# A change to a kernel

A Trainium2 kernel in Tile. Each change is traced through the code before it is run; then its result is given, and at the end why.

## The inputs

From the reference program:

~~~python
D_MODEL = 1024
BATCH = 1
SEQ = 256
DEPTH = 2
BLOCK = 128
A_WIDTH = D_MODEL // 2
A_HEAD_DIM = 64
A_HEADS = A_WIDTH // A_HEAD_DIM
A_KV_HEADS = A_HEADS // 4
WINDOW = 128
B_WIDTH = D_MODEL - A_WIDTH
SSM_GROUP = 16
SSM_GROUPS = B_WIDTH // SSM_GROUP
SSM_STATE = 64
DT_MIN = 0.001
DT_MAX = 0.1
C_WIDTH = D_MODEL
C_HEADS = A_HEADS
C_HEAD_DIM = C_WIDTH // C_HEADS
C_KV_HEADS = C_HEADS // 4
IDX_HEADS = 8
IDX_DIM = 64
TOPK_MAX = 256
NUM_BUCKETS = 32
REL_MAX_DIST = 1024
EPS = 1e-6
NEG_INF = -1e30
EVEN_SPLITS = (A_WIDTH, A_KV_HEADS * A_HEAD_DIM, A_KV_HEADS * A_HEAD_DIM, A_WIDTH, B_WIDTH, B_WIDTH)
ODD_SPLITS = (C_WIDTH, C_KV_HEADS * C_HEAD_DIM, C_KV_HEADS * C_HEAD_DIM, C_WIDTH,
              IDX_HEADS * IDX_DIM, IDX_DIM, IDX_HEADS)
N_EVEN = (DEPTH + 1) // 2
N_ODD = DEPTH // 2
GRID_W = 64
CTX_LEN = 256
N_MIXERS = 2
N_ATTN_LAYERS = (DEPTH + 1) // 2
N_SSM_LAYERS = DEPTH // 2
HEAD_DIM = 64
N_HEADS = D_MODEL // HEAD_DIM
N_KV_HEADS = N_HEADS // 4
def setup_inputs(seed=0):
    out = dict(first_inputs(seed))
    for name, value in second_inputs(seed + 1).items():
        if name != "x":
            out[name + "_2"] = value
    return out
def setup_inputs(seed=0):
    import zlib
    import numpy as np
    out = dict(_drawn_inputs(seed))
    spreads = {}
    factors = {'norm_g': 2.772,
     'ev_q_norm_g': 8.0,
     'ev_k_norm_g': 8.0,
     'ev_sinks': 4.818,
     'ev_ssm_log_dt': 3.976,
     'ev_ssm_a_re': 200.0,
     'ev_ssm_a_im': 4.087,
     'ev_ssm_b_re': 5.222,
     'ev_ssm_b_im': 5.128,
     'ev_ssm_c_re': 5.246,
     'ev_ssm_c_im': 5.494,
     'ev_glu_b': 8.0,
     'od_q_norm_g': 8.0,
     'od_k_norm_g': 8.0,
     'ada_b_2': 3.453,
     'norm_mix_g_2': 2.819,
     'norm_ffn_g_2': 2.704,
     'attn_sinks_2': 64.0,
     'ssm_conv_b_2': 64.0,
     'ssm_D_2': 120.782,
     'ssm_norm_g_2': 23.52}
    for name, (base, spread) in spreads.items():
        noise = np.random.default_rng([zlib.crc32(name.encode()), seed]).standard_normal(out[name].shape)
        drawn = base * np.exp(spread * noise) if base else spread * noise
        out[name] = __import__('jax').numpy.asarray(drawn.astype(out[name].dtype))
    for name, factor in factors.items():
        out[name] = (out[name] * factor).astype(out[name].dtype)
    return out
~~~

## The kernel

This version passes the check below. Parts that the changes do not touch are left out, as marked.

~~~python
import math
from contextlib import ExitStack
import numpy as np
import concourse.bass as bass
import concourse.tile as tile
from concourse import mybir
F32 = mybir.dt.float32
F32R = mybir.dt.float32r
BF16 = mybir.dt.bfloat16
AF = mybir.ActivationFunctionType
ALU = mybir.AluOpType
AX = mybir.AxisListType
# ... lines 13 to 21 left out
LQ = (0, 0, 0)
# ... lines 23 to 35 left out
POF = 'cd'
# ... lines 37 to 43 left out
WX = (3, 2)
# ... lines 45 to 82 left out
def build(tc, A):
    nc = tc.nc
    T, V, S, G, SY = nc.tensor, nc.vector, nc.scalar, nc.gpsimd, nc.sync
    es = ExitStack()
    PS = bass.MemoryType.PSUM
    def D(name):
        return A[name]
    def dram(a, off, ap):
        return bass.AP(tensor=a.tensor, offset=a.offset + off, ap=ap)
    def pool(name, bufs=1, space=None, right=False):
# ... lines 93 to 107 left out
        def tile(self, shape, dtype, tag, name=None):
            return self.p.tile(shape, dtype, tag=tag, bufs=self.bufs[tag], name=name or "pm")
    psx = Banks("psx", {"d": 2, "m": 2})
# ... lines 111 to 113 left out
    def mm(out, l, r, start, stop, mark=None):
        i = T.matmul(out, l, r, start=start, stop=stop)
        if mark is not None:
            marks.setdefault(mark, i.ins)
# ... lines 118 to 120 left out
    for m in range(2):
        t = res.tile([128, 1024], F32, name=f"x{m}")
        SY.dma_start(t, D("x")[0, m * 128:(m + 1) * 128, :])
        xt.append(t)
    misc = con.tile([128, 548], F32, name="misc")
    SY.dma_start(misc, D("c_misc"))
    ident = misc[:, 0:128]
# ... lines 128 to 133 left out
    flip = misc[:, 420:548]
    class Weights:
        def __init__(self, name, raw, hl, eng, stack):
# ... lines 137 to 142 left out
            self.on_pool = 0
# ... lines 144 to 150 left out
        def load(self, parts, a, b):
# ... lines 152 to 155 left out
            with tc.high_priority(offset=WPRI):
                S.activation(h[:, :n], raw[:, :n], AF.Copy)
                (G if self.on_pool > 0 else V).tensor_tensor(l[:, :n], raw[:, :n], h[:, :n].bitcast(F32), op=ALU.subtract)
            self.on_pool -= 1
            return (h[:, :n].rearrange("p (a b) -> p a b", a=a),
                    l[:, :n].rearrange("p (a b) -> p a b", a=a))
    def cols(a, ncols, n0, k0=0, kt=8):
        return [(lambda t: t, dram(a, k0 * 128 * ncols + n0, [[ncols, 128], [128 * ncols, kt], [1, 128]]))]
    cst = ExitStack()
    wx = Weights("x", *WX, SY, es)
    wc = Weights("c", *WC, SY, cst)
# ... lines 167 to 170 left out
    SY.dma_start(gn_r, dram(D("norm_g"), 0, [[128, 16], [1, 128]]))
    for c in range(3):
        wx.ahead.append(wx.fetch(cols(D("ev_w_in"), 2304, 1280 + c * 128), 8, 128))
    ident_b = con.tile([128, 128], BF16, name="ident_b")
    V.tensor_copy(ident_b, ident)
    flip_b = con.tile([128, 128], BF16, name="flip_b")
    V.tensor_copy(flip_b, flip)
# ... lines 178 to 183 left out
    def rows(tile_, r0, name, nrow):
        a = D(name)
        SY.dma_start(tile_[r0:r0 + nrow, :], dram(a, 0, [[128, nrow], [1, 128]]))
    pp = psc.tile([128, 512], F32, tag="m", name="pp")
    T.transpose(pp[:, 0:16], gn_r, ident[:16, :16])
# ... lines 189 to 192 left out
    g_q, g_k, g_oq, g_ok = par[:, 76:77], par[:, 77:78], par[:, 78:79], par[:, 79:80]
    conv_b = par[:, 80:112]
    conv_w = par[:, 128:224]
    def w_plain(a, ncols):
        def src(k0, nk, n0, n):
            return [(lambda t: t, dram(a, k0 * 128 * ncols + n0, [[ncols, 128], [128 * ncols, nk], [1, n]]))]
        return src
    def tok_step(pt, wh, wl, ks, n, actk, kt):
        for mset in ((0,), (1,)) if ks[-1] == kt - 1 else ((0, 1),):
            for k in ks:
                ah, al = actk(k)
                for m in mset:
                    sl = slice(m * 128, (m + 1) * 128)
                    mm(pt[m][:, :n], ah[:, sl], wh[:, k - ks[0]], k == 0, False)
                    mm(pt[m][:, :n], al[:, sl], wh[:, k - ks[0]], False, False)
            for k in ks:
                ah, al = actk(k)
                for m in mset:
                    sl = slice(m * 128, (m + 1) * 128)
                    mm(pt[m][:, :n], ah[:, sl], wl[:, k - ks[0]], False, k == kt - 1)
    def dense_tok(w, src, actk, kt, chunks, evac, ps, tags="ddd"):
        for ci, (n0, n) in enumerate(chunks):
            pt = [ps.tile([128, 512], F32, tag=tags[ci], name=f"pd{ps.k}{m}") for m in range(2)]
            kstep = 1024 // n
            for k0 in range(0, kt, kstep):
                ks = range(k0, min(k0 + kstep, kt))
                wh, wl = w.load(src(k0, len(ks), n0, n), len(ks), n)
                tok_step(pt, wh, wl, ks, n, actk, kt)
            for m in range(2):
                evac(ci, m, pt[m][:, :n], n0)
    def dense_whole(w, src, actk, kt, chunks, evac, ps):
        for ci, (n0, n) in enumerate(chunks):
            pt = [ps.tile([128, 512], F32, tag="d", name=f"pd{ps.k}{m}") for m in range(2)]
            kstep = 1024 // n
            for k0 in range(0, kt, kstep):
                nk = min(kstep, kt - k0)
                raw = w.fetch(src(k0, nk, n0, n), nk, n)[:, :nk * n].rearrange("p (a b) -> p a b", a=nk)
                for k in range(k0, k0 + nk):
                    for m in range(2):
                        mm(pt[m][:, :n], actk(k)[:, m * 128:(m + 1) * 128], raw[:, k - k0], k == 0, k == kt - 1)
            for m in range(2):
                evac(ci, m, pt[m][:, :n], n0)
    def feat_tile(w, parts, actk, kt, out, mark=None):
        feat_tiles(w, parts, kt, [(actk, out)], mark)
    def feat_tiles(w, parts, kt, uses, mark=None):
        wh, wl = w.load(parts, kt, 128)
        for k in range(kt):
# ... lines 240 to 243 left out
        for k in range(kt):
            for i, (actk, out) in enumerate(uses):
                mm(out, wl[:, k], actk(k)[0], False, k == kt - 1 and i == len(uses) - 1)
# ... lines 247 to 254 left out
    def square_sum(key, m, n0, xs, junk):
        if n0 == 0:
            sums[key, m] = (wk.tile([128, 4], F32, tag=f"sq{key}{m}", name="sums"), 0)
        s, j = sums[key, m]
        S.activation(junk[:, :xs.shape[1]], xs, AF.Square, accum_out=s[:, j:j + 1])
# ... lines 260 to 271 left out
    def norm_T(src, a_col, b_col, key, ps, whole=False):
# ... lines 273 to 280 left out
        for kp in range(4):
            p = ps.tile([128, 2, 2, 128], F32, tag="m", name="pnt" + ps.k)
            for a in range(2):
                for m in range(2):
                    k = 2 * kp + a
                    T.transpose(p[:, a, m, :], xn[:, m, k * 128:(k + 1) * 128], ident)
            pv = p.rearrange("p a m t -> p a (m t)")
            if b_col is None:
                for a in range(2):
                    k = 2 * kp + a
                    S.activation(H[:, k], pv[:, a], AF.Identity, scale=a_col[:, k:k + 1])
                    V.scalar_tensor_tensor(L[:, k], pv[:, a], a_col[:, k:k + 1], H[:, k].bitcast(F32),
                                           op0=ALU.mult, op1=ALU.subtract)
            else:
                t = xn[:, :, 256 * kp:256 * kp + 256]
                for a in range(2):
                    k = 2 * kp + a
                    if kp % 2:
                        S.activation(t[:, a], pv[:, a], AF.Identity, scale=a_col[:, k:k + 1], bias=b_col[:, k:k + 1])
# ... lines 300 to 307 left out
    def split(h, l, t):
        S.activation(h, t, AF.Copy)
        V.tensor_tensor(l, t, h.bitcast(F32), op=ALU.subtract)
    A_row = con.tile([128, 64], F32, name="A_row")
    def late_params():
        rp = cx.tile([128, 512], F32, tag="ntc", name="rp")
        pa_r, pb_r, a_diag = rp[:, 0:128], rp[0:96, 128:256], rp[0:64, 256:320]
        a_log, a_pos = rp[0:64, 320:321], rp[0:64, 321:323]
        V.memset(pa_r, 0.0)
        for r0, name, n in ((16, "norm_mix_g_2", 16), (32, "norm_ffn_g_2", 16),
                            (48, "ev_glu_b", 8), (56, "ev_ssm_d", 4), (60, "ssm_norm_g_2", 16),
                            (80, "ssm_conv_b_2", 32)):
            rows(pa_r, r0, name, n)
        for r, name, n in ((76, "ev_q_norm_g", 64), (77, "ev_k_norm_g", 64), (78, "od_q_norm_g", 128),
                           (79, "od_k_norm_g", 128)):
            SY.dma_start(pa_r[r:r + 1, :], dram(D(name), 0, [[0, 1], [0, 128 // n], [1, n]]))
        rows(pb_r, 0, "ssm_conv_w_2", 96)
        pp = psx.tile([128, 512], F32, tag="m")
        T.transpose(pp[:, 0:128], pa_r, ident)
        T.transpose(pp[:, 128:224], pb_r, ident[:96, :96])
        V.tensor_copy(par[:, 16:224], pp[:, 16:224])
        for lo, hi in ((60, 76), (80, 112), (128, 224)):
            V.tensor_scalar(par[:, lo:hi], pp[:, lo:hi], 0.5, None, op0=ALU.mult)
        SY.dma_start(a_log, dram(D("ssm_A_log_2"), 0, [[1, 64], [1, 1]]))
        G.tensor_tensor(a_pos[:, 0:1], ebase[0:64, 0:1], a_log, op=ALU.pow)
        V.tensor_scalar(a_log, a_log, -e_del, 1.0, op0=ALU.mult, op1=ALU.add)
        V.scalar_tensor_tensor(a_pos[:, 1:2], a_pos[:, 0:1], -1.0, a_log, op0=ALU.mult, op1=ALU.mult)
        V.tensor_scalar(a_diag, ident[0:64, 0:64], a_pos[:, 1:2], None, op0=ALU.mult)
        pp = psx.tile([128, 512], F32, tag="m", name="pp")
        mm(pp[:, 0:64], m_le[0:64, 127:128].to_broadcast([64, 128]), a_diag, True, True)
        V.tensor_copy(A_row, pp[:, 0:64])
    def bias_tables():
        t = cx.tile([128, 2048], F32, tag="cfh", name="btab")
        oh, rb, vec = t[0:33, 0:766], t[0:33, 768:776], t[0:8, 776:1542].rearrange("p (i n) -> p i n", i=2)
        SY.dma_start(oh, D("c_oh"))
        SY.dma_start(rb[0:32], D("rel_bias"))
        V.memset(rb[32:33], 1.0)
        sc = scr.tile([2, 8, 383], F32, name="bscr")
        for i in range(2):
            pv = psx.tile([128, 512], F32, tag="m", name="pbv")
            mm(pv[0:8, 0:383], rb, oh[:, i * 383:(i + 1) * 383], True, True)
            V.tensor_copy(vec[:, i], pv[0:8, 0:383])
            SY.dma_start(sc[i], vec[:, i])
        return sc
    def load_bias(t, sc, i, h0=0):
        for dst, off, n in ((t[:, :, 0:256], 0, 256), (t[:, :, 256:384], 128, 128)):
            SY.dma_start(dst, dram(sc, (i * 8 + h0) * 383 + off, [[1, 128], [383, t.shape[1]], [1, n]]))
    def head_norm(p, psrc, nh, dh, out_view, key):
        sq = p.tile([128, 512], F32, tag="th")
        n = nh * dh
        S.activation(sq[:, :n], psrc, AF.Square)
        ss = p.tile([128, 8], F32, tag="hss" + key, bufs=2)
        V.tensor_reduce(ss[:, :nh], sq[:, :n].rearrange("p (h d) -> p h d", h=nh), axis=AX.X, op=ALU.add)
        r = rstd(ss[:, :nh], dh, nh, "h" + key)
        V.tensor_tensor(out_view, psrc.rearrange("p (h d) -> p h d", h=nh),
                        r[:, :, None].to_broadcast([128, nh, dh]), op=ALU.mult)
    def gate_feat(p, dst, srcs, actk):
        for c2 in range(len(srcs) // 2):
            pg = psx.tile([128, 2, 256], F32, tag="d", name="pg")
            for c in range(2):
                feat_tile(wx, srcs[2 * c2 + c], actk, 8, pg[:, c])
            th = p.tile([128, 2, 256], F32, tag="th")
            S.activation(th, pg, AF.Tanh, scale=0.5)
            V.scalar_tensor_tensor(dst[:, 2 * c2:2 * c2 + 2].rearrange("p a b -> p (a b)"),
                                   th.rearrange("p a b -> p (a b)"), 1.0,
                                   pg.rearrange("p a b -> p (a b)"), op0=ALU.add, op1=ALU.mult)
    def even_layer(hook):
        with ExitStack() as st:
            p = st.enter_context(pool("ev"))
            w_in = D("ev_w_in")
            NW = 2304
            actk = norm_T(xt, g_norm[:, 0:8], None, "x", psx)
            wx.on_pool = LP[0]
            uT = p.tile([128, 4, 256], F32, name="uT")
            QT = p.tile([128, 4, 256], F32, name="QT")
            KT = p.tile([128, 256], F32, name="KT")
            Vt = p.tile([128, 2, 128], F32, name="Vt")
            sgb = p.tile([128, 4, 256], F32, name="sgb")
            sga = p.tile([128, 4, 256], F32, name="sga")
            at = st.enter_context(pool("evat"))
# ... lines 388 to 400 left out
            SY.dma_start(ld, dram(D("ev_ssm_log_dt"), 0, [[2, 16], [1, 2]]))
# ... lines 402 to 404 left out
            for i, s in enumerate(("re", "im")):
                SY.dma_start(braw[:, i], dram(D("ev_ssm_b_" + s), 0, [[16, 128], [2048, 16], [1, 16]]))
                SY.dma_start(craw[:, i], dram(D("ev_ssm_c_" + s), 0, [[64, 128], [8192, 4], [1, 64]]))
# ... lines 408 to 414 left out
            T.transpose(pt[:, 0:32], pr, ident[:32, :32])
            T.transpose(pt[:, 32:48], ldx.rearrange("p a b -> p (a b)"), ident[:16, :16])
# ... lines 417 to 429 left out
            V.tensor_tensor(th_l, turn, th_h.bitcast(F32), op=ALU.subtract)
# ... lines 431 to 434 left out
            def wrap(dst):
                V.tensor_scalar(kk, dst, MAGIC, -MAGIC, op0=ALU.add, op1=ALU.add)
                V.tensor_tensor(dst, dst, kk, op=ALU.subtract)
# ... lines 438 to 444 left out
            for i in range(2):
                S.activation(tr[:, i], fr[:, i], AF.Sin, scale=(-6.283185, 6.283185)[i])
# ... lines 447 to 453 left out
            V.reciprocal(rden, rden)
# ... lines 455 to 460 left out
            V.tensor_tensor(f_im, f_im, tmp, op=ALU.subtract)
# ... lines 462 to 465 left out
            bt = p.tile([128, 16, 16], F32, tag="th", name="bt")
# ... lines 467 to 470 left out
            V.tensor_tensor(bb[:, 0], bb[:, 0], bt, op=ALU.subtract)
# ... lines 472 to 475 left out
            for i in range(2):
                for e in range(2):
                    V.tensor_scalar(bd[:, :, e], bb[:, i], par64[:, e:e + 1], None, op0=ALU.mult)
                pt = psx.tile([128, 4, 128], F32, tag="m", name="pbt")
                for j in range(4):
                    T.transpose(pt[:, j], bd[:, 4 * j:4 * j + 4].rearrange("p i e h -> p (i e h)"), ident)
                S.activation(BT[:, i], pt, AF.Copy)
                cd = bd.rearrange("p i e h -> p (i e h)").rearrange("p (j e q) -> p j e q", j=4, e=2)
                for e in range(2):
                    V.tensor_scalar(cd[:, :, e], craw[:, i], par16[:, e:e + 1], None, op0=ALU.mult)
                pt = psx.tile([128, 4, 128], F32, tag="m", name="pct")
                for j in range(4):
                    T.transpose(pt[:, j], cd[:, j].rearrange("p e q -> p (e q)"), ident)
                S.activation(CT[:, i], pt, AF.Copy)
            st0.close()
            for c2 in range(2):
                pu = psx.tile([128, 2, 256], F32, tag="d", name="pu")
# ... lines 493 to 507 stand in the diff
                for jj in range(2):
                    ct, sn = (tabs[:, jj, z_] for z_ in range(2))
                    x1 = xp1
                    i4 = slice(4 * q + 2 * jj, 4 * q + 2 * jj + 2)
                    def hi(z):
                        return z[:, i4, 16:32][:, :, :, None].to_broadcast([128, 2, 16, 16])
                    def lo(z):
                        return z[:, i4, 0:16][:, :, None, :].to_broadcast([128, 2, 16, 16])
                    G.tensor_tensor(ct, hi(cos_), lo(cos_), op=ALU.mult)
                    G.tensor_tensor(x1, hi(sin_), lo(sin_), op=ALU.mult)
                    G.tensor_tensor(ct, ct, x1, op=ALU.subtract)
                    G.tensor_tensor(sn, hi(sin_), lo(cos_), op=ALU.mult)
                    G.tensor_tensor(x1, hi(cos_), lo(sin_), op=ALU.mult)
                    G.tensor_tensor(sn, sn, x1, op=ALU.add)
                    for j in range(2 * jj, 2 * jj + 2):
# ... lines 523 to 532 left out
                        G.tensor_tensor(m1[:, 0], m1[:, 0], m2[:, 1], op=ALU.subtract)
# ... lines 534 to 536 left out
                            V.tensor_tensor_scan(m1[:, ri], mg, m1[:, ri], 0.0, op0=ALU.mult, op1=ALU.add)
                        V.tensor_tensor(m2, m1, sb, op=ALU.mult)
                        for ri in range(2):
                            V.scalar_tensor_tensor(m1[:, ri], m1[:, ri], (1.0, -1.0)[ri], cb[:, ri],
                                                   op0=ALU.mult, op1=ALU.mult)
                        o = py[32 * j:32 * j + 32, 0:256]
                        cs = slice(32 * j, 32 * j + 32)
                        mm(o, CT[:, 0, q, cs], m1[:, 0], True, False)
                        mm(o, CT[:, 1, q, cs], m1[:, 1], False, False)
                        mm(o, CT[:, 0, q, cs], m2[:, 1], False, False)
                        mm(o, CT[:, 1, q, cs], m2[:, 0], False, True)
                y = uT[:, q]
                y2 = xw.tile([128, 256], F32, tag="ntx", name="y2")
                V.scalar_tensor_tensor(y, y, ssm_d[:, q:q + 1], py[:, 0:256], op0=ALU.mult, op1=ALU.add)
                S.activation(y2, y, AF.Square)
                V.tensor_scalar(y2, y2, 0.044715, 1.0, op0=ALU.mult, op1=ALU.add)
# ... lines 553 to 621 stand in the diff
            glL = at.tile([128, 4, 256], F32R, tag="Tt", bufs=2, name="glL")
            for q in range(4):
                split(glH[:, q], glL[:, q], uT[:, q])
            glu_w = D("ev_glu_w")
            hb = p.tile([128, 4], F32, name="hb")
            V.tensor_scalar(hb, glu_b[:, 4:8], 0.5, None, op0=ALU.mult)
            for c in range(4):
                pg = psx.tile([128, 2, 256], F32, tag="d", name="pglu")
                wh, wl = wx.load([(lambda t, z=z: t[:, 4 * z:4 * z + 4], dram(
                    glu_w, z * 512 + c * 128, [[1024, 128], [128 * 1024, 4], [1, 128]])) for z in range(2)], 8, 128)
                for z in range(2):
                    for k in range(4):
                        mm(pg[:, z], wh[:, 4 * z + k], glH[:, k], k == 0, False, f"glu{c}")
                        mm(pg[:, z], wh[:, 4 * z + k], glL[:, k], False, False)
                        mm(pg[:, z], wl[:, 4 * z + k], glH[:, k], False, k == 3)
                tv_ = p.tile([128, 2, 256], F32, tag="th", name="tv_")
                th, v = tv_[:, 0], tv_[:, 1]
                S.activation(th, pg[:, 1], AF.Tanh, scale=0.25, bias=hb[:, c:c + 1])
                V.tensor_scalar(v, pg[:, 0], 0.5, glu_b[:, c:c + 1], op0=ALU.mult, op1=ALU.add)
                V.scalar_tensor_tensor(v, th, 1.0, v, op0=ALU.add, op1=ALU.mult)
                V.scalar_tensor_tensor(v, v, 0.25, sgb[:, c], op0=ALU.mult, op1=ALU.mult)
                split(yH[:, 4 + c], yL[:, 4 + c], v)
            ssm.close()
            w_out = D("ev_w_out")
            def wo_src(k0, nk, n0, n):
                if k0 >= 4:
                    return w_plain(w_out, 1024)(k0, nk, n0, n)
                return [((lambda t, a=a: t[a * 64:(a + 1) * 64]),
                         dram(w_out, (a * 256 + k0 * 64) * 1024 + n0, [[1024, 64], [64 * 1024, nk], [1, n]]))
                        for a in range(2)]
            dense_tok(wx, wo_src, lambda k: (yH[:, k], yL[:, k]), 8, OUTC, add_x, psx, EVTAG)
            return sc_b
    def add_x(ci, m, ps_, n0):
        xs = xt[m][:, n0:n0 + ps_.shape[1]]
        V.tensor_tensor(xs, xs, ps_, op=ALU.add)
        square_sum("x", m, n0, xs, ps_)
    def odd_layer(sc_b):
        with ExitStack() as st:
            p = st.enter_context(pool("od"))
            w_in = D("od_w_in")
            NW = 3144
            actk = norm_T(xt, g_norm[:, 8:16], None, "x", psx)
            wx.on_pool = LP[1]
            qiT = p.tile([128, 4, 256], F32, tag="Tto", bufs=2, name="qiT")
            for c2 in range(2):
                pu = psx.tile([128, 2, 256], F32, tag="d", name="pqi")
                for c in range(2):
                    feat_tile(wx, cols(w_in, NW, 2560 + (2 * c2 + c) * 128), actk, 8, pu[:, c])
                S.activation(qiT[:, 2 * c2:2 * c2 + 2], pu, AF.Copy)
# ... lines 671 to 673 left out
            feat_tile(wx, [((lambda t, e=e: t[:, :, e * 64:e * 64 + 64]), dram(
                w_in, 3072, [[NW, 128], [128 * NW, 8], [1, 64]])) for e in range(2)], actk, 8, pu[:, 0])
            feat_tile(wx, cols(w_in, NW, 3016), actk, 8, pu[:, 1])
            S.activation(kwT, pu, AF.Copy)
            wi = p.tile([128, 2, 8], F32, name="wi")
            pt = psx.tile([128, 512], F32, tag="m", name="pwi")
            for m in range(2):
                T.transpose(pt[:, m * 128:(m + 1) * 128], wiT[:, m * 128:(m + 1) * 128], ident)
# ... lines 682 to 687 left out
            for t in (1, 0):
                n = 128 * (t + 1)
                qs = slice(t * 128, t * 128 + 128)
                sc = p.tile([128, 256], F32, tag="score")
                per = 512 // n
                for h0 in range(0, 8, 2 * per):
                    pls = [psx.tile([128, per, n], F32, tag="m", name=f"pli{e}") for e in range(2)]
                    for k in range(per):
                        for e in range(2):
                            r = slice(64 * e, 64 * e + 64)
                            mm(pls[e][:, k], qiT[r, h0 // 2 + k, qs], kiT[r, 0:n], True, True)
                    rel = []
                    for e in range(2):
                        rl = p.tile([128, per, n], F32, tag="PTo", bufs=2, name="rl")
                        S.activation(rl, pls[e], AF.Relu, scale=0.125)
                        rel.append(rl)
                    for k in range(per):
# ... lines 705 to 714 left out
            QT = p.tile([128, 8, 256], F32, name="QTo")
            KT = p.tile([128, 2, 256], F32, name="KTo")
            Vt = p.tile([128, 2, 256], F32, name="Vto")
            def q_evac(ci, m, pq, n0):
                ms = slice(m * 128, (m + 1) * 128)
                qn = p.tile([128, 4, 128], F32, tag="qno")
                nh = 4 if ci < 2 else 2
                head_norm(p, pq[:, 0:nh * 128], nh, 128, qn[:, 0:nh], "o")
                pt = psx.tile([128, 4, 128], F32, tag="m", name="pqt")
                for h in range(nh):
                    T.transpose(pt[:, h], qn[:, h], flip if ci < 2 else ident)
                if ci < 2:
                    S.activation(QT[:, 4 * ci:4 * ci + 4, ms], pt, AF.Identity, scale=g_oq)
                else:
                    S.activation(KT[:, :, ms], pt[:, 0:2], AF.Identity, scale=g_ok)
                    V.tensor_copy(Vt[:, m], pq[:, 256:512])
            dense_tok(wx, w_plain(w_in, NW), actk, 8, ((0, 512), (512, 512), (1024, 512)), q_evac, psx)
            sg = p.tile([128, 8, 256], F32, name="sgo")
            gate_feat(p, sg, [cols(w_in, NW, 1536 + c * 128) for c in range(8)], actk)
            yH = act.tile([128, 8, 256], F32R, tag="hx", name="yHo")
            yL = act.tile([128, 8, 256], F32R, tag="lx", name="yLo")
            scale = float(128 ** -0.5)
            for a in range(2):
                Tz = p.tile([128, 4, 384], F32, tag="Tzo", name="Tzo")
                load_bias(Tz, sc_b, 1, 4 * a)
                for t in (1, 0):
                    n = 128 * (t + 1)
                    qs = slice(t * 128, t * 128 + 128)
                    per = 512 // n
                    Tt = p.tile([128, 4, 256], F32, tag="Tto", bufs=2)
                    for g0 in range(0, 4, per):
                        pl = psx.tile([128, per, n], F32, tag="m", name="plo")
                        for g in range(per):
                            mm(pl[:, g], QT[:, 4 * a + g0 + g, qs], KT[:, a, 0:n], True, False)
                            mm(pl[:, g], flip_b, sel[t], False, True)
                        V.scalar_tensor_tensor(Tt[:, g0:g0 + per, 0:n], pl, scale,
                                               Tz[:, g0:g0 + per, 0:256] if t else Tz[:, g0:g0 + per, 256:384],
                                               op0=ALU.mult, op1=ALU.add)
                    mx = p.tile([128, 4, 4], F32, tag="mxo", bufs=2)
                    V.reduce_max(mx[:, 0], Tt[:, :, 0:n], axis=AX.X)
                    V.tensor_scalar(mx[:, 1], mx[:, 0], -1.0, None, op0=ALU.mult)
                    for g in range(4):
                        S.activation(Tt[:, g, 0:n], Tt[:, g, 0:n], AF.Exp, bias=mx[:, 1, g:g + 1],
                                     accum_out=mx[:, 2, g:g + 1])
                    V.reciprocal(mx[:, 3], mx[:, 2])
                    for g in range(4):
                        V.tensor_scalar(Tt[:, g, 0:n], Tt[:, g, 0:n], mx[:, 3, g:g + 1], None, op0=ALU.mult)
                    po = psx.tile([128, 4, 128], F32, tag="d", name="poo")
                    for kt in range(t + 1):
                        PT = p.tile([128, 4, 128], F32, tag="PTo", bufs=2)
                        pt = psx.tile([128, 4, 128], F32, tag="m", name="ppt")
                        for g in range(4):
                            T.transpose(pt[:, g], Tt[:, g, kt * 128:(kt + 1) * 128], flip)
                        S.activation(PT, pt, AF.Copy)
                        mm(po, Vt[:, kt, a * 128:(a + 1) * 128], PT, kt == 0, kt == t)
                    o = p.tile([128, 4, 128], F32, tag="qno", name="o")
                    V.tensor_tensor(o, po, sg[:, 4 * a:4 * a + 4, qs], op=ALU.mult)
                    S.activation(yH[:, 4 * a:4 * a + 4, qs], o, AF.Copy, scale=0.5)
                    V.scalar_tensor_tensor(yL[:, 4 * a:4 * a + 4, qs], o, 0.5,
                                           yH[:, 4 * a:4 * a + 4, qs].bitcast(F32),
                                           op0=ALU.mult, op1=ALU.subtract)
            dense_tok(wx, w_plain(D("od_w_out"), 1024), lambda k: (yH[:, k], yL[:, k]), 8,
                      OUTC, add_x, psx, EVTAG)
    cT = con.tile([128, 8, 32], F32, name="cT")
    def cond_columns():
        cr2 = cx.tile([16, 256], F32, tag="adaev", name="crows")
        cr, th = cr2[:, 0:128], cr2[:, 128:256]
        rows(cr, 0, "c_2", 8)
        SY.dma_start(cr[8:16], dram(D("c_ctx_2"), 0, [[128, 8], [1, 128]]))
        S.activation(th, cr, AF.Tanh, scale=0.5)
        V.scalar_tensor_tensor(th, th, 1.0, cr, op0=ALU.add, op1=ALU.mult)
        pt = psc.tile([128, 512], F32, tag="m", name="pcc")
        T.transpose(pt[:, 0:16], th, ident[:16, :16])
# ... lines 788 to 797 left out
    def ada_put(i, pt, off):
        ev = cx.tile([128, 256], F32, tag="adaev", name="adaev")
        S.activation(ev, pt[:, 0:256], AF.Copy)
        for v in range(2):
            SY.dma_start(dram(ada_rows(i)[0], v * 6144 + off, [[256, 4], [1, 256]]), ev[v:128:32, :])
    def ada_pe(i, grp):
        pt = psc.tile([128, 512], F32, tag="s", name="pada")
        for k in range(8):
# ... lines 806 to 810 left out
            SY.dma_start(raw, dram(D("ada_w_2"), (i * 1024 + k * 128) * 6144 + grp * 1024, [[6144, 128], [1, 1024]]))
            for q in range(4):
                T.matmul(pt[32 * q:32 * q + 32, 0:256], cT[:, k, :], raw[:, q * 256:(q + 1) * 256],
                         start=k == 0, stop=k == 7, tile_position=(0, 32 * q))
        ada_put(i, pt, grp * 1024)
    def ada_finish(i, g0, g1):
        mt = mod[i]
        s1, s2 = mod_rows[i]
        n = (g1 - g0) * 8
        rb = cx.tile([96, 256], F32, tag="adaev", name="rb")
        r, b = rb[:, 0:128], rb[:, 128:256]
        for v in range(2):
            SY.dma_start(r[n * v:n * v + n], dram(s1, v * 6144 + g0 * 1024, [[128, n], [1, 128]]))
            SY.dma_start(b[n * v:n * v + n], dram(D("ada_b_2"), i * 6144 + g0 * 1024, [[128, n], [1, 128]]))
        V.tensor_tensor(r[:2 * n], r[:2 * n], b[:2 * n], op=ALU.add)
        for v in range(2):
            SY.dma_start(dram(s2, v * 6144 + g0 * 1024, [[128, n], [1, 128]]), r[n * v:n * v + n])
        pt = psc.tile([128, 512], F32, tag="m", name="padt")
        T.transpose(pt[:, 0:2 * n], r[:2 * n], ident[:2 * n, :2 * n])
        V.tensor_copy(mt[:, :, g0:g1].rearrange("p v w k -> p v (w k)"),
                      pt[:, 0:2 * n].rearrange("p (v n) -> p v n", v=2))
        for w_, g in ((1, g_mix), (4, g_ffn)):
            if g0 <= w_ < g1:
# ... lines 834 to 836 left out
    def gate_row(p, i, v, w, tag):
        t = p.tile([128, 1024], F32, tag=tag)
        SY.dma_start(t, dram(mod_rows[i][1], v * 6144 + w * 1024, [[0, 128], [1, 1024]]))
        return t
    def add_gated(xs, grow, key, last=True, apart=0):
        hold = [None]
        def f(ci, m, ps_, n0):
            n = ps_.shape[1]
            sl = slice(n0, n0 + n)
            if n0 % 512 == 0 or not apart:
                hold[0] = xpool[key][0].tile([128, 512], F32, tag="nt" + key, name="ag")
            z = n0 % 512 if apart else 0
# ... lines 849 to 851 left out
            if last:
                square_sum(key, m, n0, xs[m][:, sl], t if apart else ps_)
# ... lines 854 to 856 left out
    def ffn(p, w, xs, i, v, key, ps, tag, halves, gate={}, amid=None):
        mt = mod[i]
        grow = gate_row(p, i, v, 5, tag + "g")
        actk = norm_T(xs, mt[:, v, 4], mt[:, v, 3], key, ps)
        if key == "x":
            w.on_pool = LP[3 + i]
        wg, wu, wd = (D(n) for n in ("ffn_w_gate_2", "ffn_w_up_2", "ffn_w_down_2"))
        o = i * 1024 * 2816
        j0 = 0
        for nh in halves:
            H = p.tile([128, nh, 256], F32R, tag=tag + "h", name="fh")
            L = p.tile([128, nh, 256], F32R, tag=tag + "l", name="fl")
            for j in range(nh):
                pg = ps.tile([128, 2, 256], F32, tag="d", name=f"pffn{ps.k}")
                for z, wz in enumerate((wg, wu)):
                    with after(gate.get(j0 + j)):
                        feat_tile(w, [(lambda t: t, dram(wz, o + (j0 + j) * 128, [[2816, 128], [128 * 2816, 8], [1, 128]]))],
                                  actk, 8, pg[:, z], f"f{key}{i}{j0 + j}")
                th = xpool[key][0].tile([128, 256], F32, tag="fth" + key, bufs=2)
                S.activation(th, pg[:, 0], AF.Tanh, scale=0.5)
                V.scalar_tensor_tensor(th, th, 1.0, pg[:, 0], op0=ALU.add, op1=ALU.mult)
                V.scalar_tensor_tensor(th, th, 0.5, pg[:, 1], op0=ALU.mult, op1=ALU.mult)
                split(H[:, j], L[:, j], th)
                if amid and j0 + j in amid:
                    amid[j0 + j]()
            def src(k0, nk, n0, n, j0=j0):
                return [(lambda t: t, dram(wd, o + (j0 + k0) * 128 * 1024 + n0, [[1024, 128], [128 * 1024, nk], [1, n]]))]
            if key == "x" and i == 1 and j0 + nh == 22:
                final["g"] = xw.tile([128, 2, 1024], F32, tag="xn", name="fg")[:, 0]
                final["o"] = p.tile([128, 2, 1024], F32, name="fo")
                SY.dma_start(final["g"], dram(D("final_norm_g_2"), 0, [[0, 128], [1, 1024]]))
            dense_tok(w, src, lambda k, H=H, L=L: (H[:, k], L[:, k]), nh, OUTC,
# ... lines 889 to 891 left out
    SY.dma_start(sink0, dram(D("attn_sinks_2"), 0, [[0, 128], [1, 16]]))
    nsink0 = con.tile([128, 16], F32, name="nsink0")
    V.tensor_scalar(nsink0, sink0, -1.0, None, op0=ALU.mult)
    def qkv_evac(p, QT, KT, Vt, rope, ps, key):
        def f(ci, m, pq, n0):
            ms = slice(m * 128, (m + 1) * 128)
            pt = ps.tile([128, 4, 128], F32, tag="m", name="pqt")
            if rope is None:
                qn = p.tile([128, 4, 2, 64], F32, tag="ntc" if key == "c" else "qnx", name="qn")
                if ci < 2:
                    S.activation(qn.rearrange("p r e d -> p e r d"), pq.rearrange("p (e r d) -> p e r d", e=2, r=4),
                                 AF.Copy)
                else:
                    S.activation(qn[:, 0:2].rearrange("p r e d -> p (r e d)"), pq[:, 0:256], AF.Copy)
            else:
                nh = 8 if ci < 2 else 4
                qn = p.tile([128, 4, 2, 64], F32, tag="ntc" if key == "c" else "qnx", name="qn")
                m2 = p.tile([128, 8, 64], F32, tag="qm" + key)
                m1 = p.tile([128, 8, 64], F32, tag="ql" + key)
                pv = pq[:, 0:nh * 64].rearrange("p (h d) -> p h d", h=nh)
                V.tensor_tensor(m1[:, :nh], pv, rope[:, m, 0, None, :].to_broadcast([128, nh, 64]), op=ALU.mult)
                p2 = pq[:, 0:nh * 64].rearrange("p (h z f) -> p h z f", z=2, f=16)
# ... lines 914 to 919 left out
                if ci < 2:
                    V.tensor_tensor(qn.rearrange("p r e d -> p e r d"),
                                    m1.rearrange("p (e r) d -> p e r d", e=2),
                                    m2.rearrange("p (e r) d -> p e r d", e=2), op=ALU.add)
                else:
                    V.tensor_tensor(qn[:, 0:2].rearrange("p r e d -> p (r e) d"), m1[:, :4], m2[:, :4], op=ALU.add)
            n = 4 if ci < 2 else 2
            for r in range(n):
                T.transpose(pt[:, r], qn[:, r].rearrange("p e d -> p (e d)"), ident)
            if key == "x":
                if ci < 2:
                    for e in range(2):
                        stack(QT[:, ci, e, :, ms], QT[:, ci, e, :, ms], pt, e)
                else:
                    keys_in(QT, KT, slice(256 + m * 128, 384 + m * 128), pt[:, 0:2])
                    V.tensor_copy(Vt[:, m], pq[:, 256:512])
                return
            if ci < 2:
                S.activation(QT[:, 4 * ci:4 * ci + 4, ms], pt, AF.Copy)
            else:
                S.activation(KT[:, :, ms], pt[:, 0:2], AF.Copy)
                V.tensor_copy(Vt[:, m], pq[:, 256:512])
        return f
    def rows_of(e):
        return slice(64 * e, 64 * e + 64)
    def stack(h, l, t, e):
        a, b = rows_of(e), rows_of(1 - e)
        S.activation(h[a], t[a], AF.Copy)
        V.tensor_tensor(l[b], t[a], h[a].bitcast(F32), op=ALU.subtract)
    def keys_in(QT, KT, ks, t):
        KH, KL = KT
        for e in range(2):
            a, b = rows_of(e), rows_of(1 - e)
            S.activation(KH[a, :, e, ks], t[a], AF.Copy)
            S.activation(KH[b, :, e, ks], t[a], AF.Copy)
            V.tensor_tensor(KL[a, :, e, ks], t[a], KH[a, :, e, ks].bitcast(F32), op=ALU.subtract)
            V.tensor_tensor(KL[b, :, e, ks], t[a], KH[a, :, e, ks].bitcast(F32), op=ALU.subtract)
    def attend(P2, p, QT, keys, vals, m, oH, oL, key, tl, tt, to, between=None):
        n = 128 * len(keys)
        per = min(2, 512 // n)
        ms = slice(m * 128, (m + 1) * 128)
        for b in range(2):
            sk, nsk = (t[:, 8 * b:8 * b + 8].rearrange("p (e r) -> p e r", e=2) for t in (sink0, nsink0))
            for r0 in (0, 2):
                P = P2[r0 // 2]
                mx = p.tile([128, 5, 2, 2], F32, tag="mx" + key, bufs=2)
                for r1 in range(0, 2, per):
                    pl = [tl[0].tile([128, per, n], F32, tag=tl[1], name=f"pl{e}{key}") for e in range(2)]
                    for r in range(per):
                        for e in range(2):
                            rw = rows_of(e)
                            ki = 0
                            if key == "x":
# ... lines 973 to 975 left out
                                mm(o, QT[:, b, e, r0 + r1 + r, ms], KH[:, b, e], True, False, f"{key}{m}{b}{r0}")
                                mm(o, QT[:, b, e, r0 + r1 + r, ms], KL[:, b, e], False, not masks)
# ... lines 978 to 980 left out
                            while ki < len(keys):
# ... lines 982 to 985 left out
                                mm(o, QT[rw, 4 * b + r0 + r1 + r, ms], kT[rw, b, t * 128:(t + w) * 128], True,
# ... lines 987 to 990 left out
                    rs = slice(r1, r1 + per)
                    for e in range(2):
                        V.reduce_max(mx[:, 0, e, rs], pl[e], axis=AX.X)
                    V.scalar_tensor_tensor(mx[:, 1, :, rs], mx[:, 0, :, rs], -0.125, nsk[:, :, r0 + r1:r0 + r1 + per],
                                           op0=ALU.mult, op1=ALU.min)
                    for r in range(per):
                        for e in range(2):
                            S.activation(P[:, e, r1 + r], pl[e][:, r], AF.Exp, scale=0.125,
                                         bias=mx[:, 1, e, r1 + r:r1 + r + 1], accum_out=mx[:, 2, e, r1 + r:r1 + r + 1])
# ... lines 1000 to 1011 left out
                po = to[0].tile([128, 2, 128], F32, tag=to[1], name="poc" + key)
                for ki in range(len(keys)):
# ... lines 1014 to 1017 left out
                    PT = p.tile([128, 2, 2, 128], F32, tag="PT" + key, bufs=2)
# ... lines 1019 to 1046 left out
    def ctx_qkv():
# ... lines 1048 to 1053 left out
        actk = norm_T(ctxt, mt[:, 1, 1], mt[:, 1, 0], "c", psc, bool(F32C))
        QT = cx.tile([128, 8, 256], F32, tag="cfh", name="QcT")
# ... lines 1056 to 1058 left out
        wc.on_pool = LQ[2]
# ... lines 1060 to 1062 left out
    def ctx_attend():
        QT = cst_["QT"]
# ... lines 1065 to 1087 left out
    def x_attention():
        with ExitStack() as st:
# ... lines 1090 to 1101 left out
            QT = p.tile([128, 2, 2, 4, 256], F32R, name="QxT")
            KT = (p.tile([128, 2, 2, 512], F32R, name="KxH"), p.tile([128, 2, 2, 512], F32R, name="KxL"))
            keys_in(QT, KT, slice(0, 256), KcT)
            Vt = p.tile([128, 2, 256], F32, name="Vx")
            dense_tok(wx, w_plain(w_qkv, 1536), actk, 8, ((1024, 512), (0, 512), (512, 512)),
                      lambda ci, m, pq, n0: qkv_evac(p, QT, KT, Vt, rope, psx, "x")((2, 0, 1)[ci], m, pq, n0), psx)
            oH = act.tile([128, 8, 256], F32R, tag="hx", name="oHx")
            oL = act.tile([128, 8, 256], F32R, tag="lx", name="oLx")
# ... lines 1110 to 1128 left out
    V.tensor_tensor(m_gt, m_ge, ident, op=ALU.subtract)
    m_lt = con.tile([128, 128], F32, name="m_lt")
    V.tensor_tensor(m_lt, m_le, ident, op=ALU.subtract)
# ... lines 1132 to 1147 left out
        pt = ps.tile([128, 512], F32, tag="m", name="pdtt")
# ... lines 1149 to 1154 left out
        V.tensor_scalar(acc, e, 2.0, None, op0=ALU.add)
        V.reciprocal(acc, acc)
        V.tensor_tensor(e, e, acc, op=ALU.mult)
        V.tensor_tensor(z2, e, e, op=ALU.mult)
# ... lines 1159 to 1161 left out
        V.scalar_tensor_tensor(acc, acc, 1.0, e, op0=ALU.add, op1=ALU.mult)
        V.tensor_scalar(y, y, 0.0, None, op0=ALU.max)
# ... lines 1164 to 1169 left out
        S.activation(t, pc, AF.Identity, scale=conv_w[:, 32 + ch:33 + ch], bias=conv_b[:, ch:ch + 1])
# ... lines 1171 to 1175 left out
        V.scalar_tensor_tensor(out, out, 1.0, t, op0=ALU.add, op1=ALU.mult)
# ... lines 1177 to 1184 left out
        actk = norm_T(ctxt, mt[:, 1, 1], mt[:, 1, 0], "c", psc)
# ... lines 1186 to 1196 left out
        V.tensor_tensor(cwt, cwt, dt, op=ALU.mult)
    def x_ssm():
        with ExitStack() as st:
# ... lines 1200 to 1206 left out
            def PT(t):
                return psx if t[0] == "x" else psc
            yH = p.tile([128, 16, 256], F32R, name="ysH")
            yL = p.tile([128, 16, 256], F32R, name="ysL")
# ... lines 1211 to 1289 left out
            for g in range(8):
# ... lines 1291 to 1320 left out
                for c in range(2):
# ... lines 1322 to 1327 left out
                    po = PT(POF).tile([128, 2, 256], F32, tag=POF[1], name="poff")
# ... lines 1329 to 1333 left out
                    (V if TAD == "V" else G).tensor_tensor(t[:, 0], t[:, 0], t[:, 1], op=ALU.add)
                    (V if TAD == "V" else G).tensor_tensor(t[:, 0], t[:, 0], xf[c][:, 1], op=ALU.add)
# ... lines 1336 to 1381 left out
    sc_b = even_layer(lambda i: [f() for f in hooks[i]])
# ... lines 1383 to 1412 left out
~~~

## The check

Each version is built for the chip and then run in the instruction-level simulator with its race detector on. The run must end, and the outputs must be finite and agree with the reference within bounds. A version can fail by a data race, a semaphore race, a deadlock, NaN or inf, wrong values, a read of memory that it has not written, or a refusal by the build. The simulator fills memory that was never written with NaN and refuses most reads of bytes that still belong to an earlier tile. Tile gives a tile its slot at its first write; tiles of one tag take their slots in the order in which the code first writes them, while other ready work may be reordered; a deadlock over slots is found when the kernel is built.

## Change 1, to the kernel above

~~~diff
--- before.py
+++ after.py
@@ -493,15 +493,78 @@
                 for c in range(2):
                     feat_tile(wx, cols(w_in, NW, 1280 + (2 * c2 + c) * 128), actk, 8, pu[:, c])
                 S.activation(uT[:, 2 * c2:2 * c2 + 2], pu, AF.Copy)
+            late_params()
+            sc_b = bias_tables()
+            def q_evac(ci, m, pq, n0):
+                qn = p.tile([128, 4, 2, 64], F32, tag="qn", bufs=1)
+                if ci == 0:
+                    head_norm(p, pq, 8, 64, qn.rearrange("p g a d -> p a g d"), "e")
+                    pt = psx.tile([128, 4, 128], F32, tag="m", name="pqt")
+                    for g in range(4):
+                        T.transpose(pt[:, g], qn[:, g].rearrange("p a d -> p (a d)"), flip)
+                    S.activation(QT[:, :, m * 128:(m + 1) * 128], pt, AF.Identity, scale=g_q)
+                else:
+                    kn = qn[:, 0]
+                    head_norm(p, pq[:, 0:128], 2, 64, kn, "e")
+                    V.tensor_copy(Vt[:, m], pq[:, 128:256])
+                    pt = psx.tile([128, 4, 128], F32, tag="m", name="pkt")
+                    T.transpose(pt[:, 0], kn.rearrange("p a d -> p (a d)"), ident)
+                    S.activation(KT[:, m * 128:(m + 1) * 128], pt[:, 0], AF.Identity, scale=g_k)
+            wx.on_pool = LQ[0]
+            dense_tok(wx, w_plain(w_in, NW), actk, 8, ((0, 512), (512, 256)), q_evac, psx)
+            wx.on_pool = LQ[1]
             gate_feat(p, sgb, [cols(w_in, NW, 1792 + c * 128) for c in range(4)], actk)
             def ga_cols(g):
                 return [((lambda t, a=a: t[:, :, a * 64:(a + 1) * 64]),
                          dram(w_in, 768 + a * 256 + g * 64, [[NW, 128], [128 * NW, 8], [1, 64]]))
                         for a in range(2)]
             gate_feat(p, sga, [ga_cols(g) for g in range(4)], actk)
-            late_params()
-            sc_b = bias_tables()
             sl = ssm.enter_context(pool("ssl"))
+            yH = act.tile([128, 8, 256], F32R, tag="hx", name="yH")
+            yL = act.tile([128, 8, 256], F32R, tag="lx", name="yL")
+            sink = at.tile([128, 8], F32, name="sink")
+            SY.dma_start(sink, dram(D("ev_sinks"), 0, [[0, 128], [1, 8]]))
+            def attention(m):
+                n = 128 * (m + 1)
+                per = 512 // n
+                ms = slice(m * 128, (m + 1) * 128)
+                po = psx.tile([128, 512], F32, tag="d", name=f"po{m}")
+                for a in range(2):
+                    r = slice(a * 64, a * 64 + 64)
+                    Tt = at.tile([128, 4, n], F32, tag="Tt", bufs=2, name="Tt")
+                    SY.dma_start(Tt, dram(sc_b, 4 * a * 383 + (0 if m else 128), [[1, 128], [383, 4], [1, n]]))
+                    for g0 in range(0, 4, per):
+                        lg = psx.tile([128, per, n], F32, tag="d", name="plg")
+                        for g in range(per):
+                            mm(lg[:, g], QT[r, g0 + g, ms], KT[r, 0:n], True, True)
+                        V.scalar_tensor_tensor(Tt[:, g0:g0 + per], lg, 0.125, Tt[:, g0:g0 + per],
+                                               op0=ALU.mult, op1=ALU.add)
+                    mx = at.tile([128, 5, 4], F32, tag="mx", bufs=2)
+                    skb = sink[:, 4 * a:4 * a + 4]
+                    V.reduce_max(mx[:, 0], Tt, axis=AX.X)
+                    V.tensor_tensor(mx[:, 0], mx[:, 0], skb, op=ALU.max)
+                    V.tensor_scalar(mx[:, 1], mx[:, 0], -1.0, None, op0=ALU.mult)
+                    V.tensor_tensor(mx[:, 2], skb, mx[:, 0], op=ALU.subtract)
+                    S.activation(mx[:, 2], mx[:, 2], AF.Exp)
+                    for g in range(4):
+                        S.activation(Tt[:, g], Tt[:, g], AF.Exp, bias=mx[:, 1, g:g + 1],
+                                     accum_out=mx[:, 3, g:g + 1])
+                    V.tensor_tensor(mx[:, 4], mx[:, 3], mx[:, 2], op=ALU.add)
+                    V.reciprocal(mx[:, 4], mx[:, 4])
+                    for g in range(4):
+                        S.activation(Tt[:, g], Tt[:, g], AF.Copy, scale=mx[:, 4, g:g + 1])
+                    for kt in range(m + 1):
+                        pt = psx.tile([128, 4, 128], F32, tag="d", name="ppt")
+                        for g in range(4):
+                            T.transpose(pt[:, g], Tt[:, g, kt * 128:(kt + 1) * 128], flip)
+                        PT = at.tile([128, 4, 128], F32, tag="PT", bufs=2)
+                        S.activation(PT, pt, AF.Copy)
+                        mm(po[r], Vt[:, kt, r], PT, kt == 0, kt == m)
+                t = p.tile([128, 4, 128], F32, tag="th", name="ao")
+                V.tensor_tensor(t, po.rearrange("p (g t) -> p g t", g=4), sga[:, :, ms], op=ALU.mult)
+                S.activation(yH[:, 0:4, ms], t, AF.Copy, scale=0.5)
+                V.scalar_tensor_tensor(yL[:, 0:4, ms], t, 0.5, yH[:, 0:4, ms].bitcast(F32),
+                                       op0=ALU.mult, op1=ALU.subtract)
             tabs = xw.tile([128, 2, 2, 2, 16, 16], F32, tag="xn", name="tabs")
             for q in range(4):
                 py = psx.tile([128, 512], F32, tag="m", name="py")
@@ -553,69 +616,8 @@
                 V.tensor_tensor(y2, y2, y, op=ALU.mult)
                 S.activation(y2, y2, AF.Tanh, scale=math.sqrt(2 / math.pi))
                 V.scalar_tensor_tensor(y, y2, 1.0, y, op0=ALU.add, op1=ALU.mult)
-            def q_evac(ci, m, pq, n0):
-                qn = p.tile([128, 4, 2, 64], F32, tag="qn", bufs=1)
-                if ci == 0:
-                    head_norm(p, pq, 8, 64, qn.rearrange("p g a d -> p a g d"), "e")
-                    pt = psx.tile([128, 4, 128], F32, tag="m", name="pqt")
-                    for g in range(4):
-                        T.transpose(pt[:, g], qn[:, g].rearrange("p a d -> p (a d)"), flip)
-                    S.activation(QT[:, :, m * 128:(m + 1) * 128], pt, AF.Identity, scale=g_q)
-                else:
-                    kn = qn[:, 0]
-                    head_norm(p, pq[:, 0:128], 2, 64, kn, "e")
-                    V.tensor_copy(Vt[:, m], pq[:, 128:256])
-                    pt = psx.tile([128, 4, 128], F32, tag="m", name="pkt")
-                    T.transpose(pt[:, 0], kn.rearrange("p a d -> p (a d)"), ident)
-                    S.activation(KT[:, m * 128:(m + 1) * 128], pt[:, 0], AF.Identity, scale=g_k)
-            wx.on_pool = LQ[0]
-            dense_tok(wx, w_plain(w_in, NW), actk, 8, ((0, 512), (512, 256)), q_evac, psx)
-            wx.on_pool = LQ[1]
-            yH = act.tile([128, 8, 256], F32R, tag="hx", name="yH")
-            yL = act.tile([128, 8, 256], F32R, tag="lx", name="yL")
-            sink = at.tile([128, 8], F32, name="sink")
-            SY.dma_start(sink, dram(D("ev_sinks"), 0, [[0, 128], [1, 8]]))
-            for m in (1, 0):
-                n = 128 * (m + 1)
-                per = 512 // n
-                ms = slice(m * 128, (m + 1) * 128)
-                po = psx.tile([128, 512], F32, tag="d", name=f"po{m}")
-                for a in range(2):
-                    r = slice(a * 64, a * 64 + 64)
-                    Tt = at.tile([128, 4, n], F32, tag="Tt", bufs=2, name="Tt")
-                    SY.dma_start(Tt, dram(sc_b, 4 * a * 383 + (0 if m else 128), [[1, 128], [383, 4], [1, n]]))
-                    for g0 in range(0, 4, per):
-                        lg = psx.tile([128, per, n], F32, tag="d", name="plg")
-                        for g in range(per):
-                            mm(lg[:, g], QT[r, g0 + g, ms], KT[r, 0:n], True, True)
-                        V.scalar_tensor_tensor(Tt[:, g0:g0 + per], lg, 0.125, Tt[:, g0:g0 + per],
-                                               op0=ALU.mult, op1=ALU.add)
-                    mx = at.tile([128, 5, 4], F32, tag="mx", bufs=2)
-                    skb = sink[:, 4 * a:4 * a + 4]
-                    V.reduce_max(mx[:, 0], Tt, axis=AX.X)
-                    V.tensor_tensor(mx[:, 0], mx[:, 0], skb, op=ALU.max)
-                    V.tensor_scalar(mx[:, 1], mx[:, 0], -1.0, None, op0=ALU.mult)
-                    V.tensor_tensor(mx[:, 2], skb, mx[:, 0], op=ALU.subtract)
-                    S.activation(mx[:, 2], mx[:, 2], AF.Exp)
-                    for g in range(4):
-                        S.activation(Tt[:, g], Tt[:, g], AF.Exp, bias=mx[:, 1, g:g + 1],
-                                     accum_out=mx[:, 3, g:g + 1])
-                    V.tensor_tensor(mx[:, 4], mx[:, 3], mx[:, 2], op=ALU.add)
-                    V.reciprocal(mx[:, 4], mx[:, 4])
-                    for g in range(4):
-                        S.activation(Tt[:, g], Tt[:, g], AF.Copy, scale=mx[:, 4, g:g + 1])
-                    for kt in range(m + 1):
-                        pt = psx.tile([128, 4, 128], F32, tag="d", name="ppt")
-                        for g in range(4):
-                            T.transpose(pt[:, g], Tt[:, g, kt * 128:(kt + 1) * 128], flip)
-                        PT = at.tile([128, 4, 128], F32, tag="PT", bufs=2)
-                        S.activation(PT, pt, AF.Copy)
-                        mm(po[r], Vt[:, kt, r], PT, kt == 0, kt == m)
-                t = p.tile([128, 4, 128], F32, tag="th", name="ao")
-                V.tensor_tensor(t, po.rearrange("p (g t) -> p g t", g=4), sga[:, :, ms], op=ALU.mult)
-                S.activation(yH[:, 0:4, ms], t, AF.Copy, scale=0.5)
-                V.scalar_tensor_tensor(yL[:, 0:4, ms], t, 0.5, yH[:, 0:4, ms].bitcast(F32),
-                                       op0=ALU.mult, op1=ALU.subtract)
+                if q in (1, 2):
+                    attention(2 - q)
             hook(0)
             hook(1)
             glH = at.tile([128, 4, 256], F32R, tag="Tt", bufs=2, name="glH")
~~~

### Trace

1. Diff in order.
   - Hunk 1a: `late_params()` and `bias_tables()` move ahead of the sigmoid-gate matmuls (`par`, `A_row`, `bscr` in DRAM, psx "m", cx "ntc" and "cfh").
   - Hunk 1b: `q_evac` and its `dense_tok` move ahead of both `gate_feat` calls and the scan loop (psx "d"/"m", p "qn"/"th", `QT`, `KT`, `Vt`). The two `wx.on_pool` settings move with them.
   - Hunk 1c: `yH`, `yL`, `sink` and the attention body, now `attention(m)`, are set up before the loop (act "hx"/"lx", at "Tt"/"mx"/"PT", psx "d", p "th").
   - Hunk 2: the old blocks vanish; `if q in (1, 2): attention(2 - q)` is added.

2. Coverage. q=0 makes no call; q=1 gives m=1; q=2 gives m=0; q=3 makes no call. Both token halves of `yH[:, 0:4]` are written, in the old order (1, 0). Feature half 4..7 is still written in the GLU loop. Nothing consumed by `dense_tok(wx, wo_src, ...)` is left unwritten.

3. Names and producers. `q_evac` reads `g_q`, `g_k` = `par[:, 76:78]`, written by `V.tensor_copy(par[:, 16:224], pp[:, 16:224])` in `late_params`, which now directly precedes it. `attention` reads `sc_b`, set before the definition; `sga`, set by the second `gate_feat`; and `sink`, loaded before the loop. Its `n`, `per`, `r`, `t` and `ms` are function locals, so the loop's `ct`, `cs`, `y` are not overwritten.

4. Could `yH` in tag "hx" displace the normalised activations while `actk` still needs them? The lines of `norm_T` that allocate `H` are left out. Taking the worst case of one shared slot: `yH` is first written by `S.activation(yH[:, 0:4, ms], ...)` at q=1. The last `actk` readers are the `gate_feat(p, sga, ...)` matmuls, before the loop. The release therefore depends only on earlier work.

5. PSUM "d", two slots. `dense_tok` chunk 0 holds two `pd` tiles while `q_evac` takes only "m"; chunk 1 follows after both evacuations. In attention(1): n=256, per=2, `lg` for g0=0 and g0=2, each freed by its vector add. Then `ppt` kt=0 is written and copied to `PT`, and `po` takes its slot at its first matmul. `ppt` kt=1 and the a=1 tiles rotate through the remaining slot. `po` ends at `V.tensor_tensor(t, po..., sga...)`. For m=0, per=4 and one `lg` per a. No third tile has to be live.

6. Does `py` cross with that? `py` is in "m" and is read by the `ssm_d` line before `attention` is called in that iteration. `attention` takes no "m" slot, and the next `py` has two slots to use.

7. Accumulation in `po`: a=0 covers partitions 0..63, a=1 covers 64..127. The Trainium skill page on PSUM says the start flag clears bits by bank and 32-partition quadrant, so the second group does not disturb the first. `ppt` and `lg` sit in the other bank.

8. "Tt", two slots: attention(1) writes two tiles, attention(0) two more, then `glH` and `glL` take the tag after the loop. Each predecessor ends within its own attention pass. "mx" and "PT" rotate likewise.

9. Tag "th" in pool `p`: `bt`, `head_norm`'s `sq`, the gate `th` and `ao`. All previous ones end before the loop. Now `ao` is first written while the loop is unfinished. Is any loop-long tile in "th"? `xp1` is live from q=0 to q=3, and its allocation is in left-out lines; so are those of `m1` and `m2`. If `xp1` held a single "th" slot, `ao` at q=1 would wait on readers at q=3. No printed line places it there; this stays a residual risk.

10. `tabs` is in xw "xn" and `y2` in "ntx"; attention touches neither. `uT` is rewritten by q and attention does not read it.

11. `LQ = (0, 0, 0)`, so the gates' low-part subtraction now runs on Vector instead of possibly Pool. It is the same SBUF-only subtraction, legal on either. The three prefetched weight blocks are still consumed first by the `uT` chunks, so fetch order matches.

12. Space: the same tiles, tags and sizes; `at`, `p` and the `ssm` pools were already open together, as `ssm.close()` follows the GLU. No growth arises.

13. Weighing: all printed dependencies point backwards, and arithmetic is unchanged. The riskiest new access is `ao` in "th" inside the scan loop; printed "th" users are finished by the end of `gate_feat(p, sga, ...)`. Passing is the forecast, with a slot deadlock through an unseen loop-long tile as the chief alternative.

Verdict before the run: it passes the check (chance of passing: 75 in 100).

### Result

The version passed the check. It also gave the right result on a Trainium2 chip.

## Why change 1 passed

A near version read memory that it had not written, or went out of bounds:

~~~text
RuntimeError: Attempt to read data for sbuf tensor par_111 (id: 17) accessed memory that's uninitialized
~~~

From that version to this one:

~~~diff
--- before.py
+++ after.py
@@ -494,4 +494,6 @@
                     feat_tile(wx, cols(w_in, NW, 1280 + (2 * c2 + c) * 128), actk, 8, pu[:, c])
                 S.activation(uT[:, 2 * c2:2 * c2 + 2], pu, AF.Copy)
+            late_params()
+            sc_b = bias_tables()
             def q_evac(ci, m, pq, n0):
                 qn = p.tile([128, 4, 2, 64], F32, tag="qn", bufs=1)
@@ -518,6 +520,4 @@
                         for a in range(2)]
             gate_feat(p, sga, [ga_cols(g) for g in range(4)], actk)
-            late_params()
-            sc_b = bias_tables()
             sl = ssm.enter_context(pool("ssl"))
             yH = act.tile([128, 8, 256], F32R, tag="hx", name="yH")
~~~

The place most easily broken is the order of `late_params()` and the moved `q_evac`. `q_evac` scales with `g_q` and `g_k`, which are `par[:, 76:77]` and `par[:, 77:78]`. The printed writer of those columns is `V.tensor_copy(par[:, 16:224], pp[:, 16:224])` inside `late_params`. Here `late_params()` stands ahead of `dense_tok(..., q_evac, psx)`, so Tile records the read as following the write.

The near version left the call behind `gate_feat(p, sga, ...)`, after the moved `dense_tok`. Its run stopped on `par_111` with "memory that's uninitialized". The message does not name the instruction; likely it was `S.activation(QT[:, :, m * 128:(m + 1) * 128], pt, AF.Identity, scale=g_q)`, the first printed reader of those columns. The rule comes from the code and the message: Tile orders accesses as traced, so a read traced before its only writer gets no edge from it.

The rest holds too. `attention(2 - q)` runs m=1 at q=1 and m=0 at q=2, after `sga`, `sc_b` and `sink` have producers. In psx "d", `po` keeps one of two slots while each `lg` or `ppt` is released by its own reader.

The trace in hindsight. The forecast was right. Step 3 decided it: it placed the write of `par[:, 76:78]` in `late_params`, directly ahead of `q_evac`, an order that the near version lacked. Step 5's slot count for "d" supports it. Step 9's list of "th" users omits `tv_`, which comes after the loop and changes nothing there. Steps 4, 9 and 12 rested partly on left-out lines: the allocation of `H`, of `xp1`, `m1` and `m2`, and the space total. The pass settles the doubt of step 9: the build found no slot deadlock from `ao` in "th" inside the scan loop.

To carry over. When a block that reads parameter columns is moved earlier in a Tile kernel, find the call that writes those exact columns and check that it is traced before the block's new place.
